# A change to a kernel

A Trainium2 kernel in raw Bass. Each change is traced through the code before it is run; then its result is given, and at the end why.

## The inputs

From the reference program:

~~~python
D_MODEL = 1024
BATCH = 1
SEQ = 512
DEPTH = 1
DEC_BATCH = 1
DEC_SEQ = 32
PAST_LEN = 512
CHUNK = 64
D_LRU = 1024
LRU_BLOCKS = 16
LRU_BW = D_LRU // LRU_BLOCKS
LRU_C = 8.0
CONV_W = 4
M_HEADS = 4
M_HD = 256
D_M = M_HEADS * M_HD
CONV_CH = D_LRU + 2 * D_M
IN_COLS = CONV_CH + 2 * D_M + 2 * M_HEADS + 2 * D_MODEL
N_GROUPS = 4
EXP_PER_GROUP = 4
N_EXPERTS = N_GROUPS * EXP_PER_GROUP
TOP_K_IN_GROUP = 2
D_EXPERT = 512
EPS = 1e-6
kernel_name = "hawk_mlstm_hmoe_streaming_step"
~~~

The reference program's inputs, by name, type and shape:

~~~text
x_prompt: float32 [1, 512, 1024]
x_sample: float32 [1, 32, 1024]
state_conv: float32 [1, 1, 3, 3072]
state_lru: float32 [1, 1, 1024]
state_mlstm_C: float32 [1, 1, 4, 256, 256]
state_mlstm_n: float32 [1, 1, 4, 256]
state_mlstm_m: float32 [1, 1, 4]
g_mix: float32 [1, 1024]
w_in: float32 [1, 1024, 7176]
b_igate: float32 [1, 4]
b_fgate: float32 [1, 4]
conv_w: float32 [1, 4, 3072]
conv_b: float32 [1, 3072]
lru_wr: float32 [1, 16, 64, 64]
lru_br: float32 [1, 1024]
lru_wi: float32 [1, 16, 64, 64]
lru_bi: float32 [1, 1024]
lru_lambda: float32 [1, 1024]
m_gn: float32 [1, 1024]
w_pa: float32 [1, 1024, 1024]
w_pb: float32 [1, 1024, 1024]
w_out: float32 [1, 1024, 1024]
g_ffn: float32 [1, 1024]
w_group: float32 [1, 1024, 4]
b_group: float32 [1, 4]
w_erouter: float32 [1, 4, 1024, 4]
b_erouter: float32 [1, 4, 4]
w_gate: float32 [1, 16, 1024, 512]
w_up: float32 [1, 16, 1024, 512]
w_down: float32 [1, 16, 512, 1024]
g_final: float32 [1024]
~~~

## The kernel

This version passes the check below. Parts that the changes do not touch are left out, as marked.

~~~python
from contextlib import ExitStack, contextmanager
import concourse.bass as bass
from concourse import mybir
P = 128
F32 = mybir.dt.float32
F32R = mybir.dt.float32r
BF16 = mybir.dt.bfloat16
I32 = mybir.dt.int32
U32 = mybir.dt.uint32
ALU = mybir.AluOpType
ACT = mybir.ActivationFunctionType
AX = mybir.AxisListType
ds = bass.ds
class Steps:
    def __init__(self, eng, sem):
        self.eng, self.sem, self.base, self.n = eng, sem, 0, 0
    def do(self, ins):
        self.n += 1
        ins.then_inc(self.sem, 1)
    def wait(self):
        self.eng.wait_ge(self.sem, self.base + self.n)
    def link(self, ins):
        self.do(ins)
        self.wait()
    @contextmanager
    def loop(self, count, per, start=0):
        base = self.base + self.n
# ... lines 28 to 31 left out
        self.base, self.n = base + count * per, 0
# ... lines 33 to 37 left out
):
    D = x_prompt.shape[2]
    LP, LS = x_prompt.shape[1], x_sample.shape[1]
    N = LP + LS
    HB = N // 2
    KT = D // P
    JP = LP // P
    J = JP + 1
    H, HD = state_mlstm_C.shape[2], state_mlstm_C.shape[3]
    CT = HD // P
# ... lines 48 to 55 left out
    NE, F = w_gate.shape[1], w_gate.shape[3]
    FT = F // P
    NR = NG + NG * EG
    EXTRA = (2 * N) // P
    TILES = NE + EXTRA
    TAB = TILES + 2
# ... lines 62 to 83 left out
    with ExitStack() as ctx:
        def sem(name):
            return ctx.enter_context(nc.semaphore(name))
# ... lines 87 to 93 stand in the diff
        def cut(name, n):
            cuts[name] = size[0]
            size[0] += -(-n // 8) * 8
        for name, n in (
            ("xh", KT * N), ("xl", KT * N), ("xpad", P - LS), ("w", RS * 2 * KT * P),
            ("lru", KT * N), ("my", KT * N), ("mb", H * N), ("en", H * N),
            ("q", CT * LN_), ("k", CT * LN_), ("xc", CT * LN_), ("cin", 2 * CIN), ("tmp", 4 * LN_),
            ("dp", 5 * 512), ("v", J * HD), ("kw", J * HD), ("c0", CT * HD), ("c0t", CT * HD),
            ("og", CT * N), ("cout", 2 * CT * HD), ("nout", 2 * HD), ("rs", 2 * N), ("qs", CT * LS),
# ... lines 103 to 108 left out
        base = -(-nc.sbuf_base // 32) * 32
# ... lines 110 to 117 left out
        def at(name, *dims, plus=0, mem=plain):
            n = 1
            for d in dims:
                n *= d
            v = mem[:, cuts[name] + plus:cuts[name] + plus + n]
            if len(dims) == 1:
                return v
            if len(dims) == 2:
                return v.rearrange("p (a b) -> p a b", a=dims[0])
            return v.rearrange("p (a b c) -> p a b c", a=dims[0], b=dims[1])
# ... lines 128 to 169 left out
        row = {n: at("tmp", N, plus=m * N)[0:H] for m, n in enumerate(["i", "lf", "b"])}
# ... lines 171 to 177 left out
        b_f = at("small", 1, plus=4)[32:32 + H]
        eps = at("small", 1, plus=6)
        warm = at("small", 1, plus=64)
        ssq = at("small", J, plus=8)
        rstd = at("small", J, plus=14)
        newt = at("small", J, plus=48)
        cl = at("small", KT, plus=20)
        ltmp = at("small", KT, plus=28)
# ... lines 186 to 192 stand in the diff
            V2C[n] = at2
            at2 += c
        V2R = at2
# ... lines 196 to 203 left out
        x2 = at("xh", J, D)
        gffn = at("xh", D, plus=J * D)
        gfin = at("xh", D, plus=J * D + D)
# ... lines 207 to 220 left out
        T = late(0, J, D)
        tT = late(J * D, 2, D)
        o = [J * D + 2 * D + KT * NR + NR]
        def small(*dims):
            n = 1
            for d in dims:
                n *= d
            got = at("xh", *dims, plus=o[0])
            o[0] += n
            assert o[0] <= cuts["w"] - cuts["xh"], o[0]
            return got
        gffc = v2t[:, V2C["gffn"]:V2C["gffn"] + KT]
        lg, chosen = small(J, NR), small(J, NG, EG)
        gmax, gidx, pg, w1, w2, dv = (small(J) for _ in range(6))
        v12, i12, e12, r12, x12, q12, t12, a12 = (small(2, J) for _ in range(8))
        t4, ohg, io4, es = small(J, NG), small(J, NG), small(J, NG), small(J, EG)
        ohe = small(2, J, EG)
        A12, tp12 = small(2, J, NE), small(2, J, NE)
# ... lines 239 to 243 left out
        te = small(TAB)
        tok_in, tok_first = small(J), small(J)
        io_tab, io_rank = at("counts", TAB), at("counts", P, plus=TAB)
        NX = TAB - NE
        bf_words = nc.alloc_sbuf_tensor_at("AT", [P, 2 * 2 * N], BF16, offset=base + 4 * (cuts["q"] + at0 + J * D + 2 * D))
        at_rank = [bf_words[:, m * J * P:(m + 1) * J * P].rearrange("p (j n) -> p j n", j=J) for m in range(2)]
        bf0 = 2 * J * P
        at_tile = bf_words[:, bf0:bf0 + 4 * J * NE].rearrange("p (m j n) -> p m j n", m=2, j=J)
        at_extra = bf_words[:, bf0:bf0 + 4 * J * NX].rearrange("p (m j n) -> p m j n", m=2, j=J)
        bf0 += 4 * J * NE
        ones_b, tri_b = bf_words[:, bf0:bf0 + P], bf_words[:, bf0 + P:bf0 + 2 * P]
        bf0 += 2 * P
# ... lines 256 to 262 stand in the diff
        xg = at("v1", D)
        xgT = parts("w", KT, P, plus=rows_at)
        hid = at("w", F, plus=rows_at + 2 * KT * P)
# ... lines 266 to 272 stand in the diff
        last_hT = [x[:, 0:FT] for x in xgT]
        last_rows = at("mb", D)
        fin = T
        PJ = ctx.enter_context(nc.psum_tensor("PJ", [P, 4, 512], F32))
        MS = ctx.enter_context(nc.psum_tensor("MS", [P, 2, 512], F32))
        NM = ctx.enter_context(nc.psum_tensor("NM", [P, 2, 512], F32))
        vec_in, small_in, consts = sem("vec_in"), sem("small_in"), sem("consts")
        x_in_landed = [sem(f"x_in_landed{j}") for j in range(J)]
# ... lines 281 to 287 stand in the diff
        x_root, xn_ready, xh_ready, x_split = sem("x_root"), sem("xn_ready"), sem("xh_ready"), sem("x_split")
        gmix_in, v_turned = sem("gmix_in"), sem("v_turned")
# ... lines 290 to 301 left out
        x2_in, late_in, late_consts = sem("x2_in"), sem("late_in"), sem("late_consts")
# ... lines 303 to 305 left out
        gaps_ready, routing_exps, extra_ready = sem("gaps_ready"), sem("routing_exps"), sem("extra_ready")
        choices_ready, cum_done, places_ready, slots_done, route_ready = (
            sem(n) for n in ("choices_ready", "cum_done", "places_ready", "slots_done", "route_ready"))
        chunk_in, chunk_hi, chunk_lo, chunk_used = (
            [sem(f"chunk_{what}{c}") for c in range(6)] for what in ("in", "hi", "lo", "used"))
# ... lines 311 to 325 stand in the diff
        FIN_SETS = (range(0, 2), range(2, J))
        NCT2 = D // P
# ... lines 328 to 331 left out
        def tok(j):
            return slice(P * j, P * j + rows_of[j])
# ... lines 334 to 341 left out
        def landed(hd, g):
# ... lines 343 to 351 left out
        def await_step(eng, semaphore, value):
            eng.wait_ge(semaphore, value)
            eng.sem_inc(waits_passed, 1)
# ... lines 355 to 360 left out
        def _(sp):
            def group(cols, w_slot):
                sp.dma_start(raw[w_slot], win[:, :, cols]).then_inc(raw_in[w_slot], 16)
            for j in range(J):
                src = x_prompt[0, tok(j), :] if j < JP else x_sample[0]
                sp.dma_start(x_in[0:rows_of[j], j, :], src).then_inc(x_in_landed[j], 16)
# ... lines 367 to 377 left out
            ):
                sp.dma_start(dst[r0:r0 + src.shape[0], :], src).then_inc(vec_in, 16)
            for cols, c0_ in ((slice(0, 32), C_I), (slice(32, P), C_F)):
                sp.dma_start(raw[RS - 1][:, :, cols], win[:, :, c0_:c0_ + cols.stop - cols.start]).then_inc(raw_in[RS - 1], 16)
            for dst, src in ((b_i, b_igate[0]), (b_f, b_fgate[0]), (m0, state_mlstm_m[0, 0])):
                sp.dma_start(dst, src.rearrange("(h a) -> h a", a=1)).then_inc(small_in, 16)
            def load_group(hd, g, wait=True):
                if wait:
                    await_step(sp, pj_full, group_used(hd, g - RS) if g >= RS else group_used(hd - 1, g - RS + NGR))
# ... lines 387 to 394 left out
            def load_state(hd):
                sp.dma_start(c0, state_mlstm_C[0, 0, ds(hd, 1)].rearrange("a (c p) k -> p (a c) k", p=P)).then_inc(c0_in, 16)
                sp.dma_start(n0row, state_mlstm_n[0, 0, ds(hd, 1)]).then_inc(c0_in, 16)
            def store_state(hd, evicted=14):
                await_step(sp, ms_free, hd * MS_HEAD + (MS_PRE + 2 + evicted))
                for m, (dC, dn) in enumerate(((p_C, p_n), (s_C, s_n))):
                    sp.dma_start(dC[0, 0, ds(hd, 1)].rearrange("a (c p) k -> p (a c) k", p=P), cout[:, m]).then_inc(head_out, 16)
                    sp.dma_start(dn[0, 0, ds(hd, 1)], nout[0:1, m, :]).then_inc(head_out, 16)
            for g in range(RS - 1):
                load_group(0, g, wait=False)
# ... lines 405 to 412 stand in the diff
                load_group(0, g)
            for g in range(RS - 2):
                load_group(1, g)
            def head_loads(hd, ahead):
                for g in range(RS - 2, NGR):
                    load_group(hd, g)
                    if g == RS - 1:
                        await_step(sp, pj_full, hd * PJ_HEAD + (PJ_B0 - PJ_HEAD + 10))
# ... lines 421 to 436 left out
            def load_mix(n, m):
                sp.dma_start(raw[m], mix_src[m][:, :, ds(n * P, P)]).then_inc(raw_in[m], 16)
# ... lines 439 to 444 left out
            def mix_loads(n):
                for m in (1, 2, 3):
                    await_step(sp, mix_full, n * 4 + (m - 3))
                    load_mix(n, m)
            with sp.Fori(1, NCT2 - 1) as n:
                mix_loads(n)
                await_step(sp, mix_full, n * 4 + 1)
# ... lines 452 to 461 left out
            sp.dma_start(x2[:, 0:JP, :], x_prompt[0].rearrange("(j p) d -> p j d", p=P)).then_inc(x2_in, 16)
            sp.dma_start(x2[0:LS, JP, :], x_sample[0]).then_inc(x2_in, 16)
            sp.dma_start(gffn, g_ffn[0].partition_broadcast(P)).then_inc(late_in, 16)
            sp.dma_start(gfin, g_final.partition_broadcast(P)).then_inc(late_in, 16)
# ... lines 466 to 479 left out
            def loads(cs, tile, e):
                for c in cs:
                    await_step(sp, chunk_lo[c], tile)
# ... lines 483 to 487 left out
            sp.wait_ge(extra_ready, 1)
            last = sp.value_load(last_i[0:1, 0:1], min_val=NE - 1, max_val=TILES - 1)
            with sp.Fori(2, TILES) as i:
                with sp.If(i + 1 < last):
                    e_next = sp.value_load(te_i[0:1, ds(i + 1, 1)], min_val=0, max_val=NE - 1)
                    e_after = sp.value_load(te_i[0:1, ds(i + 2, 1)], min_val=0, max_val=NE - 1)
# ... lines 494 to 499 stand in the diff
                sp.dma_start(dst, fin[0:rows_of[j], j, :]).then_inc(fin_out, 16)
            sp.wait_ge(fin_out, 16 * J)
        @block.gpsimd
        def _(pool):
            st = Steps(pool, steps_p)
            tt = pool.tensor_tensor
            def const(ins):
                CONSTS[0] += 1
                ins.then_inc(consts, 1)
            def then(ins):
                const(ins)
                pool.wait_ge(consts, CONSTS[0])
            const(pool.memset(ssq, 0.0))
            const(pool.memset(eps, EPS))
            const(pool.memset(ones, 1.0))
# ... lines 515 to 521 stand in the diff
            then(pool.memset(sel, 1.0))
            const(pool.affine_select(out=tri, in_=ones, compare_op=ALU.is_gt, fill=0.0, base=0,
                                     pattern=[[1, P]], channel_multiplier=-1))
            const(pool.affine_select(out=sel, in_=sel, compare_op=ALU.is_equal, fill=0.0, base=0,
                                     pattern=[[1, H], [0, P]], channel_multiplier=-1))
            def low(w, slot):
                await_step(pool, hi_done, w + 1)
# ... lines 529 to 532 left out
            def masks(hd):
                for j in range(J):
                    await_step(pool, dexp_ready, hd * J + (j + 1))
                    d = dp[:, j, P * j:P * j + P] if j < JP else dp[0:LS, j, 0:LS]
                    pool.affine_select(out=d, in_=d, compare_op=ALU.is_ge, fill=0.0, base=0,
                                       pattern=[[1, rows_of[j]]], channel_multiplier=-1).then_inc(masked, 1)
# ... lines 539 to 542 left out
            for m, dst in enumerate((p_m, s_m)):
                pool.dma_start(dst[0, 0].rearrange("(h a) -> h a", a=1), mout[:, m:m + 1]).then_inc(small_out, 16)
# ... lines 545 to 554 left out
            for m, half in enumerate(halves):
# ... lines 556 to 559 left out
                    low(n * 4 + (W_MIX + m), m)
            for c in range(5):
                low(W_OUT + c, out_slot(c))
# ... lines 563 to 586 stand in the diff
            conv_rows = PAD * NCT
            pool.dma_start(p_conv[0, 0].rearrange("t (c p) -> (t c) p", p=P), out_rows[0:conv_rows, 0, :]).then_inc(small_out, 16)
            pool.dma_start(s_conv[0, 0].rearrange("t (c p) -> (t c) p", p=P), out_rows[0:conv_rows, 1, :]).then_inc(small_out, 16)
            pool.dma_start(p_lru[0, 0].rearrange("(c p) -> c p", p=P), out_rows[0:KT, 2, :]).then_inc(small_out, 16)
            pool.dma_start(s_lru[0, 0].rearrange("(c p) -> c p", p=P), out_rows[KT:2 * KT, 2, :]).then_inc(small_out, 16)
# ... lines 592 to 625 stand in the diff
            st = Steps(act, steps_a)
            act.dma_start(gmb, g_mix[0].partition_broadcast(P)).then_inc(gmix_in, 16)
            act.wait_ge(consts, 2)
            act.activation(warm, eps, ACT.Sqrt)
            X_BATCHES = (range(0, 2), range(2, J))
            for batch in X_BATCHES:
                for j in batch:
                    n = rows_of[j]
                    act.wait_ge(x_in_landed[j], 16)
                    st.link(act.activation(x_junk[0:n], x_in[0:n, j, :], ACT.Square, accum_out=ssq[0:n, j:j + 1]))
                cols = slice(batch[0], batch[-1] + 1)
                act.activation(rstd[:, cols], ssq[:, cols], ACT.Sqrt, bias=eps, scale=1.0 / D).then_inc(x_root, 1)
            def high(slot, arrived):
                act.wait_ge(raw_in[slot], arrived)
                act.copy(hl[slot][0], raw[slot]).then_inc(hi_done, 1)
            def high_group(hd, g):
                high(g % RS, landed(hd + g // NGR, g % NGR) if g >= NGR else landed(hd, g))
            act.wait_ge(consts, NCONST)
# ... lines 644 to 664 left out
            act.activation(row["i"].rearrange("p (a n) -> p a n", a=2), gates_of[0:H], ACT.Identity, bias=b_i).then_inc(pj_free, 1)
            st.wait()
# ... lines 667 to 690 left out
            def weights_exp(hd):
                for j in range(J):
                    act.wait_ge(dist_ready, hd * J + (j + 1))
                    d = dp[:, j, P * j:LP] if j < JP else dp[0:LS, j, 0:LS]
                    act.activation(d, d, ACT.Exp, scale=-1.0).then_inc(dexp_ready, 1)
            def squares(hd):
# ... lines 697 to 699 left out
                act.activation(sq[:, :, LP:N], m_y[:, ds(hd * CT, CT), LP:N], ACT.Square).then_inc(sq_ready, 1)
# ... lines 701 to 703 left out
            def second_part(hd):
# ... lines 705 to 712 left out
                if isinstance(hd, int) and hd == 0:
                    for s in range(2):
                        act.wait_ge(ms_full, MS_COLS + s + 1)
                        st.do(act.copy(gcol[:, 0:JP, s * H:(s + 1) * H], MS[:, s, 0:JP * H].rearrange("p (j h) -> p j h", j=JP)))
                        act.copy(gcol[0:LS, JP, s * H:(s + 1) * H], MS[0:LS, s, JP * H:J * H]).then_inc(gcol_ready, 1)
                    act.wait_ge(gcol_ready, 2)
                    st.wait()
                    act.sem_inc(ms_free, 2)
# ... lines 721 to 729 left out
                def decay(c):
# ... lines 731 to 733 left out
                    scale = cl[:, ds(hd * CT + c, 1)]
                    act.activation(tmp[:, 2, :], ri[c][:, 0, :], ACT.Exp, scale=scale)
                    act.activation(tmp[:, 3, :], ri[c][:, 0, :], ACT.Tanh, scale=scale).then_inc(decay_ready, 1)
                def root(c):
                    act.wait_ge(poly_ready, hd * CT + (c + 1))
                    act.activation(tmp[:, 3, :], ri[c][:, 0, :], ACT.Sqrt, scale=-1.0).then_inc(root_ready, 1)
# ... lines 740 to 756 left out
            act.activation(inter_row, row["M"][:, LP:N], ACT.Exp, bias=m0, scale=-1.0).then_inc(rows_ready, 1)
            act.wait_ge(rows_ready, 1)
            st.wait()
            for m, src in enumerate((row["M"], row["ex"])):
                act.dma_start(rows_dram[m * H * N:(m + 1) * H * N].rearrange("(h n) -> h n", h=H), src).then_inc(rows_out, 16)
            act.dma_start(rows_dram[2 * H * N:2 * H * N + H * LS].rearrange("(h n) -> h n", h=H), inter_row).then_inc(rows_out, 16)
# ... lines 763 to 768 left out
            act.dma_start(Inter.rearrange("p h s -> p (h s)"), rows_dram[2 * H * N:2 * H * N + H * LS].partition_broadcast(P)).then_inc(rows_back, 16)
# ... lines 770 to 774 left out
            with act.Fori(1, H) as hd:
# ... lines 776 to 781 left out
                weights_exp(hd)
                to_conv(hd, 3)
                high_group(hd, 7)
# ... lines 785 to 791 stand in the diff
            def gate(n, m):
                high_mix(n, m + 3)
# ... lines 794 to 800 left out
            for half in halves:
                act.copy(branch[0][0][:, half], lru_y[:, half]).then_inc(branch_hi, 1)
            gate(0, 1)
            head_root(H - 1, 13)
            for m, kts in enumerate(by_head):
                act.wait_ge(my_done, H - 1 + m)
                act.copy(branch[1][0][:, kts], m_y[:, kts]).then_inc(branch_hi, 1)
# ... lines 808 to 816 left out
            act.wait_ge(late_consts, NLATE)
            act.wait_ge(merged_split, NCT2 + 1)
            def x2_square(u, half):
                j, cols = ORDER[u], slice(half * HALF, (half + 1) * HALF)
# ... lines 821 to 824 left out
                act.activation(x2_junk[0:n], x2[0:n, j, cols], ACT.Square, accum_out=ssqp[0:n, j, half:half + 1]).then_inc(x2_squares, 1)
# ... lines 826 to 832 left out
            def finish_x2(u):
# ... lines 834 to 838 left out
                act.activation(rstd[0:n, j:j + 1], ssqp[0:n, j, 1:2], ACT.Sqrt, bias=half_ms[0:n, j:j + 1], scale=1.0 / D).then_inc(x2_root, 1)
# ... lines 840 to 842 left out
                act.activation(T[0:n, j, :], T[0:n, j, :], ACT.Copy, scale=rstd[0:n, j:j + 1]).then_inc(t_ready, 1)
# ... lines 844 to 850 left out
            def high_chunk(c, i):
# ... lines 852 to 854 left out
                act.copy(moe_hl[c][0], moe_raw[c]).then_inc(chunk_hi[c], 1)
# ... lines 856 to 858 left out
            def turned_rows(n):
                act.wait_ge(xT_full, n)
# ... lines 861 to 877 stand in the diff
            act.activation(dv, dv, ACT.Exp).then_inc(routing_exps, 1)
            act.activation(warm, eps, ACT.Sigmoid)
# ... lines 880 to 888 left out
            act.wait_ge(extra_ready, 1)
            high_chunk(5, 0)
            def stage(i):
                high_chunk(0, i + 1)
                gate(i)
                high_chunk(1, i + 1)
                high_chunk(2, i + 1)
                turned_rows(i + 2)
                high_chunk(3, i + 1)
                high_chunk(4, i)
                result(i)
                turned_hidden(i)
                high_chunk(5, i)
            stage(1)
            last = act.value_load(last_i[0:1, 0:1], min_val=NE - 1, max_val=TILES - 1)
            with act.Fori(2, TILES) as i:
                with act.If(i < last):
                    stage(i)
            gate(last)
            for c in (4, 5):
                act.wait_ge(chunk_in[c], last * 16 + 16)
                await_step(act, chunk_used[c - 4], last + 1)
                act.copy(last_hl[c - 4][0], moe_raw[c]).then_inc(chunk_hi[c], 1)
            act.wait_ge(hT_full, last + 1)
# ... lines 913 to 931 stand in the diff
        @block.tensor
        def _(pe):
            pe.wait_ge(consts, NCONST)
# ... lines 935 to 979 left out
            def second_part(hd):
# ... lines 981 to 985 left out
                await_step(pe, bd_in, hd * 64 + 64)
# ... lines 987 to 1114 left out
            def out_pass(u, kt, half):
                j, c = ORDER[u], half * 4 + kt // 2
                cols = slice((kt % 2) * HALF, (kt % 2 + 1) * HALF)
# ... lines 1118 to 1132 left out
            pe.wait_ge(late_consts, NLATE)
# ... lines 1134 to 1192 left out
            def turn_rows(n):
                await_step(pe, xg_in, n * 16)
# ... lines 1195 to 1197 left out
                last.then_inc(xT_full, 1)
# ... lines 1199 to 1230 left out
            pe.wait_ge(extra_ready, 1)
# ... lines 1232 to 1254 left out
        def _(dve):
            st = Steps(dve, steps_v)
            tt, ts, stt = dve.tensor_tensor, dve.tensor_scalar, dve.scalar_tensor_tensor
# ... lines 1258 to 1276 left out
            def normalise(j):
                n = rows_of[j]
                stt(x_in[0:n, j, :], x_in[0:n, j, :], rstd[0:n, j:j + 1], gmb[0:n], ALU.mult, ALU.mult).then_inc(xn_ready, 1)
            def rest_of_x(j):
                n = rows_of[j]
                for half in range(2):
# ... lines 1283 to 1287 left out
                    dve.sem_inc(ms_free, 1)
# ... lines 1289 to 1308 left out
            dve.sem_inc(v_turned, 1)
# ... lines 1310 to 1317 left out
            st.wait()
# ... lines 1319 to 1323 left out
            st.wait()
# ... lines 1325 to 1334 left out
            def distances(hd):
                for j in range(J):
                    n = rows_of[j]
                    d, m = (dp[:, j, P * j:LP], slice(P * j, LP)) if j < JP else (dp[0:n, j, 0:LS], slice(LP, N))
                    ts(d, line(Mb[0:n, ds(hd, 1), m]), gcol[0:n, j, ds(hd, 1)], 0.0, ALU.subtract, ALU.max).then_inc(dist_ready, 1)
                for c in range(CT):
                    st.do(ts(n0rep[:, c, :], ones, v2t[:, ds(hd * CT + (V2C["n0"] + c), 1)], None, ALU.mult))
            def conv(hd, t):
                c = t % 2
                tile0 = (KT, 2 * KT, 0)[t // 2] + c
                dst = (q, k, xc)[t // 2][:, c, :]
# ... lines 1346 to 1351 left out
                st.wait()
                cw = [v1t[:, ds(hd * CT + (V1C["cw"] + tap * NCT + tile0), 1)] for tap in range(TAPS)]
                st.link(ts(dst, buf[:, 0:LN_], cw[0], v1t[:, ds(hd * CT + (V1C["cb"] + tile0), 1)], ALU.mult, ALU.add))
                for tap in range(1, TAPS):
                    ins = stt(dst, buf[:, tap:tap + LN_], cw[tap], dst, ALU.mult, ALU.add)
                    st.link(ins) if tap < TAPS - 1 else ins.then_inc(conv_done, 1)
            def silu(hd, s):
# ... lines 1359 to 1362 left out
                else:
                    stt(x, x, float(HD) ** -0.5, bsig[:, s % 2, :], ALU.mult, ALU.mult).then_inc(silu_done, 1)
            def lru(hd, c):
# ... lines 1366 to 1368 left out
                stt(r, r, 1.0, tmp[:, 3, :], ALU.add, ALU.mult).then_inc(poly_ready, 1)
# ... lines 1370 to 1374 left out
                dve.tensor_tensor_scan(y[:, LP:N], tmp[:, 2, S0:S0 + LS], u[:, S0:S0 + LS],
                                       v2t[:, ds(hd * CT + (V2C["h0"] + c), 1)], ALU.mult, ALU.add).then_inc(lru_done, 1)
# ... lines 1377 to 1399 left out
            def head_results(hd):
# ... lines 1401 to 1410 left out
                st.wait()
# ... lines 1412 to 1422 left out
            def mean_squares(hd, u0=14):
                st.wait()
# ... lines 1425 to 1429 left out
            def branch_rows(hd):
# ... lines 1431 to 1436 left out
                st.wait()
# ... lines 1438 to 1486 left out
            with st.loop(NCT2, 2) as n:
                dve.wait_ge(merged_split, n + 1)
                for m in range(2):
# ... lines 1490 to 1492 left out
                    dst = mrg_in[m].rearrange("p (a n) -> p a n", a=2)
                    tt(dst, PJ[:, 2 * m:2 * m + 2, 0:HB], xv, ALU.mult).then_inc(mul_done, 1)
# ... lines 1495 to 1504 left out
            dve.sem_inc(ms_free, 1)
# ... lines 1506 to 1510 left out
            dve.wait_ge(late_consts, NLATE)
            def add_x2(u, half):
                j, cols = ORDER[u], slice(half * HALF, (half + 1) * HALF)
# ... lines 1514 to 1523 left out
            ts(half_ms, ssqp[:, :, 0], 1.0 / D, EPS, ALU.mult, ALU.add).then_inc(half_ready, 1)
            for u in range(J):
# ... lines 1526 to 1529 left out
                tt(T[0:n, j, :], x2[0:n, j, :], gffn[0:n], ALU.mult).then_inc(t_mul, 1)
# ... lines 1531 to 1547 left out
            st.wait()
            L = st.link
            def spread(x, n):
                return x.unsqueeze(2).to_broadcast([P, J, n])
# ... lines 1552 to 1569 left out
            st.wait()
            tt(AA[:, 0:J, :], A12[:, 0], A12[:, 1], ALU.add).then_inc(choices_ready, 1)
# ... lines 1572 to 1579 left out
            cum = NM[:, 1, 0:J * NE].rearrange("p (j e) -> p j e", j=J).unsqueeze(1).to_broadcast([P, 2, J, NE])
            L(tt(tp12, cum, A12, ALU.mult))
            L(dve.tensor_reduce(r12, tp12, AX.X, ALU.add))
            for m in range(2):
                tt(at_rank[m], ior, spread(r12[:, m, :], P), ALU.is_equal).then_inc(places_ready, 1)
            st.do(dve.tensor_copy(ne, NM[:, 1, J * NE:(J + 1) * NE]))
            st.do(tt(t4, gl, spread(gmax, NG), ALU.subtract))
# ... lines 1587 to 1593 stand in the diff
                for m in range(2, J):
                    L(stt(ext, ne, float(P * m) + 0.5, ext, ALU.is_gt, ALU.add))
                L(dve.tensor_tensor_scan(xin, ones[:, 0:NE], ext, 0.0, ALU.mult, ALU.add))
                st.do(ts(tot, xin[:, NE - 1:NE], float(NE - 1), None, ALU.add))
                L(tt(xex, xin, ext, ALU.subtract))
                st.do(dve.tensor_copy(last_i, tot))
                st.do(stt(e12, gidx.unsqueeze(1).to_broadcast([P, 2, J]), float(EG), i12, ALU.mult, ALU.add))
                st.do(ts(q12, r12, float(P) - 0.5, None, ALU.is_gt))
# ... lines 1602 to 1611 left out
            def extra_places():
                iox = io_tab[:, NE:TAB].unsqueeze(1).unsqueeze(1).to_broadcast([P, 2, J, NX])
                st.do(tt(cmp8, xin.unsqueeze(1).to_broadcast([P, EXTRA, NE]), ioe.unsqueeze(2).to_broadcast([P, EXTRA, NE]), ALU.is_le))
                L(tt(is_extra, iox, spread2(t12, NX), ALU.is_equal))
                st.do(dve.tensor_reduce(te[:, NE:TILES], cmp8, AX.X, ALU.add))
                for m in range(2):
                    st.do(tt(at_rank[m], ior, spread(r12[:, m, :], P), ALU.is_equal))
                    st.do(tt(at_extra[:, :, :, m * NX:(m + 1) * NX], is_extra, token((tok_in, tok_first)[m], NX), ALU.mult))
# ... lines 1620 to 1632 stand in the diff
                L(dve.tensor_reduce(pg, t4, AX.X, ALU.add))
                L(dve.reciprocal(pg, pg))
# ... lines 1635 to 1641 stand in the diff
            def gate(i):
                dve.wait_ge(sg_ready, i + 1)
                tt(sg, PJ[:, 0, :], sg, ALU.mult).then_inc(gs_ready, 1)
            def hidden(i):
                dve.wait_ge(gs_ready, i + 1)
                dve.wait_ge(chunk_used[3], i + 1)
                tt(hid, PJ[:, 1, :], sg, ALU.mult).then_inc(hid_ready, 1)
            def rest_of_hidden(i):
                dve.wait_ge(hT_hi, i + 1)
                tt(line(hidT[1]), NM[:, 0, :], line(hidT[0]).bitcast(F32), ALU.subtract).then_inc(hidT_ready, 1)
# ... lines 1652 to 1669 left out
            def stage(i):
                low_chunk(0, i + 1)
                gate(i)
                low_chunk(1, i + 1)
                low_chunk(2, i + 1)
                hidden(i)
                rest_of_rows(i + 2)
                low_chunk(3, i + 1)
# ... lines 1678 to 1685 stand in the diff
                    stage(i)
            def low_last(c):
                dve.wait_ge(chunk_hi[c], last + 1)
                tt(last_hl[c - 4][1], moe_raw[c], last_hl[c - 4][0].bitcast(F32), ALU.subtract).then_inc(chunk_lo[c], 1)
            gate(last)
            low_last(4)
            hidden(last)
            low_last(5)
# ... lines 1694 to 1716 stand in the diff
        'm_gn', 'w_pa', 'w_pb', 'w_out', 'g_ffn', 'w_group', 'b_group', 'w_erouter', 'b_erouter',
        'w_gate', 'w_up', 'w_down', 'g_final']
_OUTS = [(1, 512, 1024), (1, 32, 1024), (1, 1, 3, 3072), (1, 1, 1024), (1, 1, 4, 256, 256), (1, 1, 4, 256), (1, 1, 4),
# ... lines 1720 to 1736 left out
~~~

## The check

Each version is built for the chip and then run in the instruction-level simulator with its race detector on. The run must end, and the outputs must be finite and agree with the reference within bounds. A version can fail by a data race, a semaphore race, a deadlock, NaN or inf, wrong values, a read of memory that it has not written, or a refusal by the build. The simulator fills memory that was never written with NaN and refuses most reads of bytes that still belong to an earlier tile. The race detector takes semaphore waits and drains, with what follows from them, as order. Queue order serves between TensorE's matmuls and transposes, except in the row-tile case below; on another engine it does not order a compute instruction's write after an earlier compute instruction's read, whatever the distance. It also counts as data races, when nothing orders them, two engines on one PSUM bank and 32-partition quadrant, reads included; two matmuls from different row tiles of one tiling mode into one bank and quadrant; and two Pool instructions in which different Q7 cores both read or both write the same 16 partitions, the cores being counted from each operand's start partition. A wait on an engine's compute instruction covers its earlier compute instructions. Most reads of SBUF or PSUM bytes last written under another tensor's name are refused, padding included.

## Change 1, to the kernel above

~~~diff
--- before.py
+++ after.py
@@ -87,7 +87,8 @@
         def dram(name, shape, dt):
             return nc.dram_tensor(name, shape, dt, kind="Internal").ap()
         t_dram = dram("t_rows", [N, D], F32)
-        y_dram = dram("expert_rows", [TILES * P, D], F32)
+        sums_dram = dram("token_sums", [N, D], F32)
+        choice_dram = dram("choice_weights", [N * NE, 1], F32)
         rows_dram = dram("gate_rows", [2 * H * N + H * LS], F32)
         size = [0]
         cuts = {}
@@ -186,7 +187,6 @@
         neg_last = at("small", 2, plus=36)[0:H]
         x_junk = at("en", D)
         x2_junk = at("rs", D // 2)
-        zeros = at("my", D, plus=(KT - 2) * N)
         V1C = {"cw": 0, "cb": TAPS * NCT, "lam": TAPS * NCT + NCT}
         V2C, at2 = {}, 0
         for n, c in (("br", KT), ("bi", KT), ("gn", KT), ("h0", KT), ("n0", KT), ("sc", PAD * NCT), ("gffn", KT)):
@@ -256,7 +256,9 @@
         AA = bf_words[:, bf0:bf0 + (J + 1) * NE].rearrange("p (j n) -> p j n", j=J + 1)
         assert bf0 + (J + 1) * NE <= 2 * 2 * N and NX <= NE
         is_extra = late(J * D, 2, J, NX)
-        slot_i = small(2, J).bitcast(U32)
+        choice = small(J, NE)
+        choice_id = small(TAB).bitcast(U32)
+        row_w = small(2)
         te_i = small(TAB).bitcast(I32)
         last_i = small(1).bitcast(I32)
         ids = small(TAB).bitcast(U32)
@@ -266,7 +268,7 @@
         sg = at("w", F, plus=tail_at)
         hidT = parts("xh", FT, P, plus=J * D)
         yt = at("sig", D)
-        idcur = at("small", 2, plus=60).bitcast(U32)
+        row_id, place_id, w_id, last_w_id = (at("small", 1, plus=60 + m).bitcast(U32) for m in range(4))
         assert cuts["v1"] + D <= cuts["cols"] and cuts["sig"] + D <= cuts["counts"]
         ya, yb = at("w", J, D), at("w", J, D, plus=J * D)
         last_hl = [parts("w", FT // 2, D, plus=a - cuts["w"]) for a in split_at[0:2]]
@@ -281,7 +283,7 @@
         raw_in = [sem(f"raw_in{n}") for n in range(RS)]
         hi_done, lo_done = sem("hi_done"), sem("lo_done")
         c0_in, bd_in, head_out = sem("c0_in"), sem("bd_in"), sem("head_out")
-        small_out, rows_zeroed, waits_passed = sem("small_out"), sem("rows_zeroed"), sem("waits_passed")
+        small_out, waits_passed = sem("small_out"), sem("waits_passed")
         ms_full, ms_free, pj_full, pj_free = sem("ms_full"), sem("ms_free"), sem("pj_full"), sem("pj_free")
         nm_full, nm_free = sem("nm_full"), sem("nm_free")
         steps_v, steps_a, steps_p = sem("steps_v"), sem("steps_a"), sem("steps_p")
@@ -311,15 +313,16 @@
         xg_in, xT_full, xT_hi, xgT_ready = sem("xg_in"), sem("xT_full"), sem("xT_hi"), sem("xgT_ready")
         sg_ready, gs_ready, hid_ready, hT_full, hT_hi, hidT_ready = (
             sem(n) for n in ("sg_ready", "gs_ready", "hid_ready", "hT_full", "hT_hi", "hidT_ready"))
-        y_ready, y_out, moe_done = sem("y_ready"), sem("y_out"), sem("moe_done")
+        y_ready, sums_out = sem("y_ready"), sem("sums_out")
+        choice_ready, choice_out, row_w_in = sem("choice_ready"), sem("choice_out"), sem("row_w_in")
+        row_copied, place_copied, w_copied, xg_cleared = sem("row_copied"), sem("place_copied"), sem("w_copied"), sem("xg_cleared")
         last_full, last_copied = sem("last_full"), sem("last_copied")
         ya_in = [sem(f"ya_in{j}") for j in range(J)]
-        sum_ready, sum_squares, fin_root, fin_out = (
-            sem(n) for n in ("sum_ready", "sum_squares", "fin_root", "fin_out"))
+        sum_squares, fin_root, fin_out = (sem(n) for n in ("sum_squares", "fin_root", "fin_out"))
         fin_ready = [sem(f"fin_ready{j}") for j in range(J)]
         rows_of = [P] * JP + [LS]
         CONSTS, LATE_CONSTS = [0], [0]
-        NCONST, NLATE = 12, 13
+        NCONST, NLATE = 11, 12
         ORDER = [JP] + list(range(JP))
         HALF = D // 2
         V_HEAD = 59
@@ -405,8 +408,6 @@
             sp.wait_ge(consts, NCONST)
             load_gates(0)
             load_state(0)
-            for m in range(NE, TILES):
-                sp.dma_start(y_dram[m * P:(m + 1) * P, :], zeros).then_inc(rows_zeroed, 16)
             sp.wait_ge(pj_full, PJ_A0)
             load_group(0, RS - 1, wait=False)
             for g in range(RS, NGR):
@@ -494,6 +495,9 @@
                     loads(range(4), i + 2, e_after)
                     loads((4, 5), i + 1, e_next)
             loads((4, 5), last, sp.value_load(te_i[0:1, ds(last, 1)], min_val=0, max_val=NE - 1))
+            await_step(sp, sums_out, last * 16 + 16 * (J + 1))
+            for j in range(J):
+                sp.dma_start(ya[0:rows_of[j], j, :], sums_dram[tok(j), :]).then_inc(ya_in[j], 16)
             for j in range(J):
                 sp.wait_ge(fin_ready[j], 1)
                 dst = y_prompt[0, P * j:P * (j + 1), :] if j < JP else y_sample[0]
@@ -515,7 +519,6 @@
             then(pool.memset(ident, 0.0))
             const(pool.affine_select(out=ident, in_=ident, compare_op=ALU.not_equal, fill=1.0, base=0,
                                      pattern=[[-1, P]], channel_multiplier=1))
-            const(pool.memset(zeros, 0.0))
             const(pool.memset(at("xpad", P - LS, mem=rounded).bitcast(F32), 0.0))
             const(pool.memset(cin, 0.0))
             const(pool.memset(bd, 0.0))
@@ -563,24 +566,21 @@
             def late_const(ins):
                 LATE_CONSTS[0] += 1
                 ins.then_inc(late_consts, 1)
-            def count(out, pattern, mult=0):
-                late_const(pool.iota(out, pattern=pattern, base=0, channel_multiplier=mult, allow_small_or_imprecise_dtypes=True))
+            def count(out, pattern, mult=0, base=0):
+                late_const(pool.iota(out, pattern=pattern, base=base, channel_multiplier=mult, allow_small_or_imprecise_dtypes=True))
             pool.wait_ge(mix_full, 4 * NCT2)
             count(io4, [[0, J], [1, NG]])
             count(ioe, [[1, EXTRA]])
             count(te, [[1, TAB]])
-            count(tok_in, [[0, J]], 1)
-            count(tok_first, [[P, J]])
+            count(tok_in, [[0, J]], 1, base=-P)
+            count(tok_first, [[P, J]], base=P - N)
             count(io_tab, [[1, TAB]])
             count(io_rank, [[1, P]])
             late_const(pool.memset(lg, 0.0))
             late_const(pool.memset(AA[:, J, :], 0.0))
             late_const(pool.memset(ssqp, 0.0))
             late_const(pool.memset(ssq, 0.0))
-            pool.wait_ge(late_consts, LATE_CONSTS[0])
-            for x in (tok_in, tok_first):
-                late_const(pool.affine_select(out=x, in_=x, compare_op=ALU.is_ge, fill=0.0, base=N - 1,
-                                              pattern=[[-P, J]], channel_multiplier=-1))
+            late_const(pool.memset(row_w, 0.0))
             for c in range(5, 8):
                 low(W_OUT + c, out_slot(c))
             pool.wait_ge(rows_copied, 3)
@@ -592,34 +592,64 @@
             for u, j in enumerate(ORDER):
                 pool.wait_ge(t_ready, u + 1)
                 pool.dma_start(t_dram[tok(j), :], T[0:rows_of[j], j, :]).then_inc(t_out, 16)
+            pool.memset(xg, 0.0).then_inc(xg_cleared, 1)
+            pool.wait_ge(xg_cleared, 1)
+            def row(index):
+                return bass.IndirectOffsetOnAxis(ap=index, axis=0)
             def gather_rows(index):
-                pool.indirect_dma_start(out=xg, out_offset=None, in_=t_dram,
-                                        in_offset=bass.IndirectOffsetOnAxis(ap=index, axis=0)).then_inc(xg_in, 16)
+                pool.indirect_dma_start(out=xg, out_offset=None, in_=t_dram, in_offset=row(index),
+                                        bounds_check=N - 1, oob_is_err=False).then_inc(xg_in, 16)
             def gather(col):
-                pool.tensor_copy(idcur[:, 0:1], ids[:, ds(col, 1)]).then_inc(steps_p, 1)
-                await_step(pool, steps_p, col - 1)
-                gather_rows(idcur[:, 0:1])
+                pool.tensor_copy(row_id, ids[:, ds(col, 1)]).then_inc(row_copied, 1)
+                await_step(pool, row_copied, col - 1)
+                gather_rows(row_id)
+            def gather_weight(out, index):
+                pool.indirect_dma_start(out=out, out_offset=None, in_=choice_dram, in_offset=row(index),
+                                        bounds_check=N * NE - 1, oob_is_err=False).then_inc(row_w_in, 16)
+            def add_to_sums(index, rows):
+                pool.indirect_dma_start(out=sums_dram, out_offset=row(index), in_=rows, in_offset=None,
+                                        bounds_check=N - 1, oob_is_err=False, compute_op=ALU.add).then_inc(sums_out, 16)
+            def scatter(i):
+                await_step(pool, y_ready, i)
+                pool.tensor_copy(place_id, ids[:, ds(i - 1, 1)]).then_inc(place_copied, 1)
+                await_step(pool, place_copied, i)
+                add_to_sums(place_id, yt)
             pool.wait_ge(route_ready, 1)
             pool.wait_ge(t_out, 16 * J)
             gather_rows(ids[:, 0:1])
+            for j in range(J):
+                pool.dma_start(sums_dram[tok(j), :], x2[0:rows_of[j], j, :]).then_inc(sums_out, 16)
             pool.wait_ge(xT_full, 1)
             gather_rows(ids[:, 1:2])
+            pool.wait_ge(xT_full, 2)
+            gather(2)
+            pool.wait_ge(choice_ready, 1)
+            pool.dma_start(choice_dram[0:LP * NE, :].rearrange("(j p e) a -> p j (e a)", p=P, e=NE), choice[:, 0:JP, :]).then_inc(choice_out, 16)
+            pool.dma_start(choice_dram[LP * NE:N * NE, :].rearrange("(p e) a -> p (e a)", e=NE), choice[0:LS, JP, :]).then_inc(choice_out, 16)
+            pool.wait_ge(choice_out, 32)
+            gather_weight(row_w[:, 0:1], choice_id[:, 0:1])
+            pool.wait_ge(sums_out, 16 * J)
             def stage(i):
                 await_step(pool, xT_full, i + 2)
                 gather(i + 2)
-            stage(0)
+                scatter(i)
+                pool.tensor_copy(w_id, choice_id[:, ds(i, 1)]).then_inc(w_copied, 1)
+                await_step(pool, w_copied, i)
+                gather_weight(row_w[:, 0:1], w_id)
             stage(1)
-            pool.wait_ge(extra_ready, 1)
             last = pool.value_load(last_i[0:1, 0:1], min_val=NE - 1, max_val=TILES - 1)
             with pool.Fori(2, TILES) as i:
                 with pool.If(i < last):
                     stage(i)
-            pool.wait_ge(moe_done, 1)
-            for j in range(J):
-                n = rows_of[j]
-                for m, dst in enumerate((ya, yb)):
-                    pool.indirect_dma_start(out=dst[0:n, j, :], out_offset=None, in_=y_dram,
-                                            in_offset=bass.IndirectOffsetOnAxis(ap=slot_i[0:n, m, j:j + 1], axis=0)).then_inc(ya_in[j], 16)
+            pool.tensor_copy(last_w_id, choice_id[:, ds(last, 1)]).then_inc(w_copied, 1)
+            await_step(pool, w_copied, last)
+            gather_weight(row_w[:, 1:2], last_w_id)
+            scatter(last)
+            await_step(pool, last_copied, 2)
+            await_step(pool, sums_out, last * 16 + 16 * J)
+            pool.tensor_copy(place_id, ids[:, ds(last, 1)]).then_inc(place_copied, 1)
+            await_step(pool, place_copied, last + 1)
+            add_to_sums(place_id, last_rows)
             pool.wait_ge(small_out, 16 * 6)
         @block.scalar
         def _(act):
@@ -785,7 +815,6 @@
                 sigmoid_qk(hd, 2)
                 head_root(hd - 1)
                 sigmoid_qk(hd, 3)
-                act.wait_ge(rows_zeroed, 16 * EXTRA)
                 second_part(hd)
             def high_mix(n, m):
                 high(m % 4, mix_landed(n + m // 4, m % 4))
@@ -861,17 +890,15 @@
                 act.copy(xgT[0].rearrange("p k n -> p (k n)"), MS.rearrange("p a n -> p (a n)")).then_inc(xT_hi, 1)
             def result(i):
                 act.wait_ge(chunk_used[5], i)
-                await_step(act, y_out, i * 16)
-                act.copy(yt, PJ[:, 2:4, :].rearrange("p a n -> p (a n)")).then_inc(y_ready, 1)
-                act.wait_ge(y_ready, i)
-                act.dma_start(y_dram[ds(i * P - P, P), :], yt).then_inc(y_out, 16)
+                await_step(act, sums_out, i * 16 + 16 * (J - 1))
+                await_step(act, row_w_in, i * 16)
+                act.activation(yt, PJ[:, 2:4, :].rearrange("p a n -> p (a n)"), ACT.Copy, scale=row_w[:, 0:1]).then_inc(y_ready, 1)
             def gate(i):
                 act.wait_ge(chunk_used[1], i + 1)
                 act.activation(sg, PJ[:, 0, :], ACT.Sigmoid).then_inc(sg_ready, 1)
             def turned_hidden(i):
                 act.wait_ge(hT_full, i + 1)
                 act.copy(hidT[0].rearrange("p f n -> p (f n)"), NM[:, 0, :]).then_inc(hT_hi, 1)
-            act.sem_inc(y_out, 16)
             turned_rows(1)
             act.wait_ge(gaps_ready, 1)
             act.activation(t4, t4, ACT.Exp).then_inc(routing_exps, 1)
@@ -913,19 +940,16 @@
             act.copy(last_hT[0].rearrange("p f n -> p (f n)"), NM[:, 0, :]).then_inc(hT_hi, 1)
             result(last)
             act.wait_ge(chunk_lo[0], last + 1)
+            await_step(act, row_w_in, last * 16 + 16)
             for half in range(2):
                 cols = slice(512 * half, 512 * half + 512)
                 act.wait_ge(last_full, half + 1)
-                act.copy(last_rows[:, cols], PJ[:, half, :]).then_inc(last_copied, 1)
-                act.wait_ge(last_copied, half + 1)
-                act.dma_start(y_dram[ds(last * P, P), cols], last_rows[:, cols]).then_inc(y_out, 16)
-            await_step(act, y_out, last * 16 + 48)
-            act.sem_inc(moe_done, 1)
+                act.activation(last_rows[:, cols], PJ[:, half, :], ACT.Copy, scale=row_w[:, 1:2]).then_inc(last_copied, 1)
             for group in FIN_SETS:
                 for j in group:
                     n = rows_of[j]
-                    act.wait_ge(sum_ready, j + 1)
-                    act.activation(ya[0:n, j, :], fin[0:n, j, :], ACT.Square, accum_out=ssq[0:n, j:j + 1]).then_inc(sum_squares, 1)
+                    act.wait_ge(ya_in[j], 16)
+                    act.activation(yb[0:n, j, :], ya[0:n, j, :], ACT.Square, accum_out=ssq[0:n, j:j + 1]).then_inc(sum_squares, 1)
                 cols = slice(group[0], group[-1] + 1)
                 act.wait_ge(sum_squares, group[-1] + 1)
                 act.activation(rstd[:, cols], ssq[:, cols], ACT.Sqrt, bias=eps, scale=1.0 / D).then_inc(fin_root, 1)
@@ -1587,7 +1611,7 @@
             tt(dv, v12[:, 1, :], v12[:, 0, :], ALU.subtract).then_inc(gaps_ready, 1)
             dve.wait_ge(slots_done, 1)
             L(dve.tensor_copy(tp12[:, 0, 0, :], NM[:, 0, 128 + NE:128 + 2 * NE]))
-            L(tt(ids[:, 0:NE], NM[:, 0, 128:128 + NE], tp12[:, 0, 0, :], ALU.add))
+            L(stt(ids[:, 0:NE], NM[:, 0, 128:128 + NE], float(N), tp12[:, 0, 0, :], ALU.add, ALU.add))
             dve.sem_inc(route_ready, 1)
             def extra_tiles():
                 L(ts(ext, ne, float(P) + 0.5, None, ALU.is_gt))
@@ -1620,13 +1644,11 @@
                 st.wait()
                 dve.sem_inc(places_ready, 1)
                 L(ts(te, te, float(NE - 1), None, ALU.min))
-                st.do(dve.tensor_copy(te_i, te))
-                L(stt(a12, t12, float(P), r12, ALU.mult, ALU.add))
-                L(dve.tensor_copy(slot_i, a12))
+                L(dve.tensor_copy(te_i, te))
             def extra_rows():
                 dve.wait_ge(slots_done, 2)
                 L(dve.tensor_copy(tp12[:, 0, 0, 0:NX], PJ[:, 2, NX:2 * NX]))
-                L(tt(ids[:, NE:TAB], PJ[:, 2, 0:NX], tp12[:, 0, 0, 0:NX], ALU.add))
+                L(stt(ids[:, NE:TAB], PJ[:, 2, 0:NX], float(N), tp12[:, 0, 0, 0:NX], ALU.add, ALU.add))
                 dve.sem_inc(extra_ready, 1)
             def choice_weights():
                 dve.wait_ge(routing_exps, 2)
@@ -1635,7 +1657,13 @@
                 L(ts(w1, dv, 1.0, None, ALU.add))
                 L(dve.reciprocal(w1, w1))
                 L(tt(w1, w1, pg, ALU.mult))
-                st.do(tt(w2, w1, dv, ALU.mult))
+                L(tt(w2, w1, dv, ALU.mult))
+                for m, w in enumerate((w1, w2)):
+                    st.do(tt(tp12[:, m], A12[:, m], spread(w, NE), ALU.mult))
+                st.wait()
+                st.do(tt(choice, tp12[:, 0], tp12[:, 1], ALU.add))
+                L(stt(choice_id, ids, float(NE), te, ALU.mult, ALU.add))
+                dve.sem_inc(choice_ready, 1)
             def rest_of_rows(n):
                 dve.wait_ge(xT_hi, n)
                 tt(line(xgT[1]), line(MS), line(xgT[0]).bitcast(F32), ALU.subtract).then_inc(xgT_ready, 1)
@@ -1678,8 +1706,8 @@
                 low_chunk(4, i)
                 rest_of_hidden(i)
                 low_chunk(5, i)
+            choice_weights()
             stage(1)
-            choice_weights()
             last = dve.value_load(last_i[0:1, 0:1], min_val=NE - 1, max_val=TILES - 1)
             with dve.Fori(2, TILES) as i:
                 with dve.If(i < last):
@@ -1694,23 +1722,13 @@
             dve.wait_ge(hT_hi, last + 1)
             tt(line(last_hT[1]), NM[:, 0, :], line(last_hT[0]).bitcast(F32), ALU.subtract).then_inc(hidT_ready, 1)
             fv = Steps(dve, sem("sum_steps"))
-            def add_rows(j):
-                n = rows_of[j]
-                dve.wait_ge(ya_in[j], 32)
-                fv.link(stt(fin[0:n, j, :], ya[0:n, j, :], w1[0:n, j:j + 1], x2[0:n, j, :], ALU.mult, ALU.add))
-                stt(fin[0:n, j, :], yb[0:n, j, :], w2[0:n, j:j + 1], fin[0:n, j, :], ALU.mult, ALU.add).then_inc(sum_ready, 1)
             def finish(g):
                 dve.wait_ge(fin_root, g + 1)
                 refine(fv, slice(0, P), slice(FIN_SETS[g][0], FIN_SETS[g][-1] + 1))
                 for j in FIN_SETS[g]:
                     n = rows_of[j]
-                    stt(fin[0:n, j, :], fin[0:n, j, :], rstd[0:n, j:j + 1], gfin[0:n], ALU.mult, ALU.mult).then_inc(fin_ready[j], 1)
-            add_rows(0)
-            add_rows(1)
-            add_rows(2)
+                    stt(fin[0:n, j, :], ya[0:n, j, :], rstd[0:n, j:j + 1], gfin[0:n], ALU.mult, ALU.mult).then_inc(fin_ready[j], 1)
             finish(0)
-            add_rows(3)
-            add_rows(4)
             finish(1)
 _INS = ['x_prompt', 'x_sample', 'state_conv', 'state_lru', 'state_mlstm_C', 'state_mlstm_n', 'state_mlstm_m',
         'g_mix', 'w_in', 'b_igate', 'b_fgate', 'conv_w', 'conv_b', 'lru_wr', 'lru_br', 'lru_wi', 'lru_bi', 'lru_lambda',
~~~

### Trace

1. The diff, in its order.
- `y_dram` goes. `sums_dram` [544, 1024] and `choice_dram` [8704, 1] arrive.
- `zeros` and its memset go. `slot_i` gives way to `choice`, `choice_id`, `row_w`. `idcur` gives way to four one-column index tiles at "small" 60..63.
- Semaphores `rows_zeroed`, `y_out`, `moe_done`, `sum_ready` go. `sums_out`, `choice_ready`, `choice_out`, `row_w_in`, `row_copied`, `place_copied`, `w_copied`, `xg_cleared` arrive.
- `NCONST` becomes 11 and `NLATE` 12.
- SP drops the zero stores and loads `ya` from `sums_dram`.
- Pool changes the token iotas, clears `xg`, gathers with bounds, gathers row weights and scatter-adds `yt` and `last_rows`.
- ACT scales by `row_w` in `result` and on the last rows, and squares `ya` into `yb`.
- DVE adds N to `ids`, builds `choice` and `choice_id`, moves `choice_weights` before `stage(1)`, and drops `add_rows`.

2. Do the constant counts agree? One early memset is removed: 12 to 11. Late ones are seven iotas, four memsets and `row_w`: 12. The removed selects took two off and `row_w` puts one on, so 13 becomes 12. Both agree.

3. Does an empty slot index a real row? `tok_in` is p - 128 and `tok_first` is 128j - 416, so they sum to 128j + p - 544. DVE adds 544. Token 0 gives 0, token 543 gives 543, and an empty slot gives 544, beyond `bounds_check=N - 1`. Row j=4, p=32 also gives 544. The first parts -416, -288, -160, -32, 96 and the second parts -128..-1 are exact in bf16. `choice_id` for an empty slot is 544*16 + te, at least 8704, past 8703. Its layout, token*16 + expert, matches `"(j p e) a -> p j (e a)"`. Skipped gather rows keep the cleared or earlier finite contents, and their scatter is skipped too, so the values hold.

4. Does one accumulating scatter repeat a destination? The Trainium skill's DMA page warns that duplicates lose additions. A tile holds one expert's tokens, a token appears once under an expert, and empty slots are out of bounds. No repeat follows.

5. Can two scatters overlap? The five initial stores bring `sums_out` to 80, and Pool waits `16 * J`. `result(1)` waits 16 + 64 = 80; `result(2)` waits 96, which is scatter 1 complete. Scatter 2 waits for `y_ready` 2, so it follows scatter 1. Before the final scatter Pool waits last*16 + 80, the five stores plus scatters 1..last. SP waits last*16 + 96. This chain protects `yt`, `place_id` and the sums, the page's accumulate hazard included.

6. The row gathers: `gather(2)` waits `row_copied` 1, `gather(3)` waits 2, and `stage(i)` waits i + 1. Each follows `xT_full` i + 2, which PE raises after `xg_in` reaches the previous gather's full count. `row_id` and `xg` are free. The greatest column read is last + 1, at most 24, inside 26.

7. Is the cleared `xg` region still read? The memset follows five `t_ready` waits but precedes `route_ready`. The cuts after "v1" and the reader of `gffc` are left out, so an overlap with a live operand cannot be settled. No fault is printed there.

8. The weights. `def gather_weight` increments `row_w_in` by 16. The first call, for column 0, serves `result(1)`, which waits 16. In `stage(1)` Pool waits `y_ready` 1 in `scatter(1)`, then copies column 1, waits `w_copied` 1 and gathers into `row_w[:, 0:1]`; the count ends at 32 for `result(2)`. In `stage(5)` the fifth copy is followed by the sixth gather, ending at 96 for `result(6)`. Before each of these gathers, `scatter(i)` needs `y_ready` i, itself behind `row_w_in` i*16. So the earlier weight gather is complete and `w_id` and `row_w[:, 0:1]` are free. Within the loop there is one such gather in flight.

9. Does that hold at the loop's exit? Take last = 15. `stage(14)` issues `gather_weight(row_w[:, 0:1], w_id)`, the 15th gather, meant to raise `row_w_in` from 224 to 240. The next Pool lines are `pool.tensor_copy(last_w_id, ...)`, `await_step(pool, w_copied, last)` and `gather_weight(row_w[:, 1:2], last_w_id)`, the 16th gather, also incrementing `row_w_in`. The wait between them is on `w_copied`, a Pool copy's semaphore. `scatter(last)`, which would hold Pool until `result(last)` has passed, comes only after the 16th gather is issued. Two gathers are therefore in flight on one semaphore.

10. Who waits in between? ACT in `result(15)` executes `await_step(act, row_w_in, i * 16)`, that is 240, then reads `row_w[:, 0:1]`. The Trainium skill's DMA page states that each of 16 engines posts its own increment, that DMAs on one queue are not ordered in completion, and that two in flight on one semaphore can let the earlier wait pass early. With 15 increments from gather 15 and one from gather 16, the count is 240 and some weights have not landed. Different increments can meet the wait. Could another wait cover it? `chunk_used[5]` and `sums_out` at 15*16 + 64 = 304 concern the matmuls and scatter 14; neither follows from gather 15's completion. The later ACT wait of 256 covers both gathers but only protects the last rows. Nothing closes this.

11. The remaining places. `w2` is linked before use; `tp12` is written after its earlier use on DVE and waited for. `choice_ready` follows `choice_id`, and Pool waits for both `choice_out` increments together. DVE's moved `choice_weights` needs ACT's two exponentials, issued ahead of `stage(1)`, so no cycle shows. `ya` is loaded after the final scatter, which follows `last_copied` 2 and hence the final matmuls. `fin` is written after `fin_root`, with T's stores long complete. `ssq` is cleared among the late constants. Index copies run on Pool in SBUF, and the scaled PSUM copies on ACT are legal.

12. The scatter chain and bounds arithmetic hold. The fault is the unseparated pair of weight gathers at the loop's exit, present for every value of `last`, since the issue lines never wait between them. It is a semaphore whose threshold may be met by the wrong DMA, with the unordered read of `row_w` as its consequence. The forecast is a semaphore race; the remaining doubt is whether the detector orders two gathers of one queue, and the unseen cuts around `xg`.

Verdict before the run: it fails with a semaphore race (chance of passing: 24 in 100).

### Result

The version failed with a semaphore race.

~~~text
SemaphoreRace: Activation (I-1784) waits for semaphore $231 row_w_in >= 256, which can be met by Pool (I-961) (incremented it to 256) and also by Pool (I-977) (incremented it to 272): on hardware the wait may pass after either.
~~~

## Trying a fix

Steps 9 and 10 found this. The run has last = 16: Pool (I-961) is the sixteenth gather, to 256, Pool (I-977) the exit gather into `row_w[:, 1:2]`, to 272, and Activation (I-1784) is the wait of `result(16)`. Pool must see 256 before issuing I-977.

~~~diff
--- before.py
+++ after.py
@@ -644,4 +644,5 @@
             pool.tensor_copy(last_w_id, choice_id[:, ds(last, 1)]).then_inc(w_copied, 1)
             await_step(pool, w_copied, last)
+            await_step(pool, row_w_in, last * 16)
             gather_weight(row_w[:, 1:2], last_w_id)
             scatter(last)
~~~

The exit gather is now issued after Pool has seen all `last` earlier gathers land, so its increment follows those that the wait for 256 counts. The target is last * 16, which gathers 1 to last supply without help from ACT, so no cycle arises. The other gathers and scatters are already separated by `y_ready`, `xT_full` or `sums_out`. What remains is a fault hidden so far: the early clearing of `xg` over cuts left out, or wrong values. Chance of passing: 77 in 100.

The patched version passed the check.

The run confirms that the wait on `row_w_in` closes the reported race and that no further fault shows in the check; the patched version was not run on a chip. The patch cures the fault. The try's words "without help from ACT" hold only from the added wait on: gathers 2 to `last` are each issued behind a `y_ready` that ACT raises, but all of them are issued by then, so the wait needs nothing more from ACT. The patch gives up the overlap of the last two weight gathers. A semaphore of its own for the gather into `row_w[:, 1:2]`, awaited by ACT before the last rows are scaled, would keep that overlap.

## Why change 1 failed

The rule is on the Trainium skill's DMA page: the 16 engines finish independently, so when two DMAs in flight share a semaphore, a wait that counts only the first can be filled by increments of the second. A wait for the full count of all of them, as on `choice_out`, is safe. Inside the loop, `scatter(i)` waits for `y_ready` i, hence for `result(i)`, before the next weight gather is issued; before the change no weight gather existed. By that page a chip could be harmed too: ACT could scale `yt` by older contents of `row_w[:, 0:1]` on some partitions (not run).

The trace in hindsight. Steps 9 and 10 decided it. Their example takes `last` = 15; the run met the same pair of gathers with `last` = 16. Step 8 rightly cleared the loop body through `y_ready`. Step 12's words that the issue lines "never wait between them" are too broad: the `w_copied` wait that step 9 names stands there, but it does not cover the first gather. Step 12's doubt, whether the detector orders two gathers of one queue, is settled by the message for this wait: it does not order their increments of `row_w_in`. Step 7 rested on left-out cuts; the patched version keeps the `xg` memset and passes, so the check finds no fault there. The patched version also keeps the scatter chain, the bounds and the constant counts that steps 2 to 6 cleared.

To carry over. When a loop's per-trip DMA is followed by a peeled last one on the same semaphore, and some wait counts the last loop DMA but not the peeled one, check that the peeled one's increment is ordered after that wait, or after the increments that it counts. The wait that separated the DMAs inside the loop may not stand between these two.
